# A change to a kernel

A Trainium2 kernel in Tile. Each change is traced through the code before it is run; then its result is given, and at the end why.

## The inputs

From the reference program:

~~~python
D_MODEL = 1024
BATCH = 1
SEQ = 512
DEPTH = 2
GRID_W = 64
CTX_LEN = 256
N_MIXERS = 2
N_ATTN_LAYERS = (DEPTH + N_MIXERS - 1) // N_MIXERS
N_RET_LAYERS = DEPTH // N_MIXERS
HEAD_DIM = 64
N_HEADS = D_MODEL // HEAD_DIM
N_KV_HEADS = N_HEADS // 4
GQA_GROUP = N_HEADS // N_KV_HEADS
WINDOW = 128
ATTN_BLOCK = 128
ATTN_PROJ = (N_HEADS + 2 * N_KV_HEADS) * HEAD_DIM
RET_HEADS = D_MODEL // 256
RET_QK_DIM = D_MODEL // RET_HEADS
RET_V_DIM = 2 * D_MODEL // RET_HEADS
RET_VWIDTH = 2 * D_MODEL
RET_CHUNK = 128
RET_PROJ = 2 * D_MODEL + 2 * RET_VWIDTH
D_FF = -(-8 * D_MODEL // (3 * 256)) * 256
ROPE_BASE = 10000.0
EPS = 1e-6
NEG_INF = -1e30
kernel_name = 'hybrid_swa_sink_retention_dit'
_drawn_inputs = setup_inputs
def setup_inputs(seed: int = 0) -> dict:
    key = jax.random.key(seed)
    ks = jax.random.split(key, 19)
    f32 = jnp.float32
    def nrm(k, shape, scale):
        return jax.random.normal(k, shape, f32) * scale
    gamma = 1.0 - 2.0 ** (-5.0 - np.arange(RET_HEADS))
    decay_init = jnp.asarray(np.log(gamma / (1.0 - gamma)), dtype=f32)
    return {
        'x': nrm(ks[0], (BATCH, SEQ, D_MODEL), 1.0),
        'c': nrm(ks[1], (BATCH, D_MODEL), 1.0),
        'ctx': nrm(ks[2], (BATCH, CTX_LEN, D_MODEL), 1.0),
        'c_ctx': nrm(ks[3], (D_MODEL,), 1.0),
        'ada_w': nrm(ks[4], (DEPTH, D_MODEL, 6 * D_MODEL), 0.5 * D_MODEL ** -0.5),
        'ada_b': nrm(ks[5], (DEPTH, 6 * D_MODEL), 0.02),
        'norm1_g': 1.0 + nrm(ks[6], (DEPTH, D_MODEL), 0.02),
        'norm2_g': 1.0 + nrm(ks[7], (DEPTH, D_MODEL), 0.02),
        'ffn_w_in': nrm(ks[8], (DEPTH, D_MODEL, 2 * D_FF), D_MODEL ** -0.5),
        'ffn_w_out': nrm(ks[9], (DEPTH, D_FF, D_MODEL), D_FF ** -0.5),
        'attn_w_qkv': nrm(ks[10], (N_ATTN_LAYERS, D_MODEL, ATTN_PROJ), D_MODEL ** -0.5),
        'attn_q_norm': 1.0 + nrm(ks[11], (N_ATTN_LAYERS, HEAD_DIM), 0.02),
        'attn_k_norm': 1.0 + nrm(ks[12], (N_ATTN_LAYERS, HEAD_DIM), 0.02),
        'attn_sink': nrm(ks[13], (N_ATTN_LAYERS, N_HEADS), 0.5),
        'attn_w_o': nrm(ks[14], (N_ATTN_LAYERS, N_HEADS * HEAD_DIM, D_MODEL), (N_HEADS * HEAD_DIM) ** -0.5),
        'ret_w_qkvg': nrm(ks[15], (N_RET_LAYERS, D_MODEL, RET_PROJ), D_MODEL ** -0.5),
        'ret_decay_logit': decay_init[None, None, :] + nrm(ks[16], (N_RET_LAYERS, 2, RET_HEADS), 0.01),
        'ret_gn_g': 1.0 + nrm(ks[17], (N_RET_LAYERS, RET_VWIDTH), 0.02),
        'ret_w_o': nrm(ks[18], (N_RET_LAYERS, RET_VWIDTH, D_MODEL), RET_VWIDTH ** -0.5),
    }
def setup_inputs(seed=0):
    import zlib
    import numpy as np
    out = dict(_drawn_inputs(seed))
    spreads = {}
    factors = {'norm1_g': 7.681,
     'norm2_g': 6.412,
     'attn_q_norm': 8.0,
     'attn_k_norm': 8.0,
     'attn_sink': 8.0,
     'ret_gn_g': 8.0}
    for name, (base, spread) in spreads.items():
        noise = np.random.default_rng([zlib.crc32(name.encode()), seed]).standard_normal(out[name].shape)
        drawn = base * np.exp(spread * noise) if base else spread * noise
        out[name] = jnp.asarray(drawn.astype(out[name].dtype))
    for name, factor in factors.items():
        out[name] = (out[name] * factor).astype(out[name].dtype)
    return out
~~~

## The kernel

This version passes the check below. Parts that the changes do not touch are left out, as marked.

~~~python
import math
from contextlib import ExitStack
import concourse.bass as bass
import concourse.tile as tile
from concourse import mybir
from concourse._compat import with_exitstack
F32 = mybir.dt.float32
F32R = mybir.dt.float32r
BF16 = mybir.dt.bfloat16
AF = mybir.ActivationFunctionType
ALU = mybir.AluOpType
P = 128
# ... lines 13 to 15 left out
SC = 256
# ... lines 17 to 42 left out
def dit_kernel(ctx, tc, xT, cT, crow, small, consts, masks, tabs0, tabs1, jtab, adaQ, adaN, adaT, wst, out):
    nc = tc.nc
    mult, add, sub = ALU.mult, ALU.add, ALU.subtract
# ... lines 46 to 50 left out
    rp = ctx.enter_context(tc.tile_pool(name="rp", bufs=1, reuse_waits="tile"))
    psJ = ctx.enter_context(tc.tile_pool(name="psJ", bufs=1, reuse_waits="tile", space=PSUM))
    def T(pool, cols, tag, bufs, dt=F32):
        return pool.tile([P, cols], dt, tag=tag, bufs=bufs, name=tag)
# ... lines 55 to 75 left out
    def after(ins, others):
        for o in others:
            tc.add_manual_dep(ins.ins, o.ins.name, order, reason="table set turn")
    def ln_exp_turn():
        pre = nc.scalar.preload_act_table_set("natural_log_exp_and_others")
        after(pre, turn["silu"])
        turn.update(pre=pre, lnexp=[], silu=[])
    def lnexp(*args, **kw):
        ins = nc.scalar.activation(*args, **kw)
        after(ins, [turn["pre"]])
        turn["lnexp"].append(ins)
        return ins
    def silu(out_, in_):
        ins = nc.scalar.activation(out_, in_, AF.Silu)
        after(ins, turn["silu"][:1] or turn["lnexp"])
        turn["silu"].append(ins)
# ... lines 92 to 102 left out
        bufs = own
# ... lines 104 to 109 left out
    def next_w(pool, own=2, raw=None, behind=(), low=()):
        raw = raw or w_raw()
        hi, lo = w_parts(pool, own)
        after(nc.scalar.copy(hi, raw), behind)
        after(nc.vector.tensor_tensor(lo, raw, hi, op=sub), low)
        return hi, lo
    def mm3(o, w, x, first, last, behind=()):
        whi, wlo = w
        xhi, xlo = x
        after(nc.tensor.matmul(o, whi, xhi, start=first, stop=False), behind)
# ... lines 120 to 124 left out
    def project_pair(ws, hs, os, between=None, at=2):
        for k in range(KT):
            for w, o in zip(ws, os):
                ins = mm3(o, (w[0][:, k * P:(k + 1) * P], w[1][:, k * P:(k + 1) * P]), hs[k], k == 0, k == KT - 1)
            if k == at and between:
                between([ins])
# ... lines 131 to 152 left out
    def neg_half_rstd(y, z, tot, count):
        first = lnexp(y, tot, AF.Ln, scale=1.0 / count, bias=eps)
        lnexp(y, y, AF.Exp, scale=-0.5)
        square = nc.scalar.activation(z, y, AF.Square, scale=0.5 / math.sqrt(count))
        nc.vector.scalar_tensor_tensor(z, tot, count * EPS, z, add, mult)
# ... lines 158 to 160 left out
    def add_square(s, k, t, c=slice(None), eng=nc.vector, tmp=t_sq, fresh=True):
# ... lines 162 to 166 left out
        ins = nc.scalar.activation(sq, t[:, c], AF.Square)
        eng.tensor_tensor(ssq[s][:, c], ssq[s][:, c], sq, op=add)
        return ins
    def rms(s, c=slice(None), bank=pj, behind=()):
        y = ssq[s][:, c]
        n = y.shape[1]
        tot = bank()[:, :n]
        after(nc.tensor.matmul(tot, ones, y, start=True, stop=True), behind)
        return neg_half_rstd(y, t_sq(n), tot, D)
# ... lines 176 to 185 left out
    def modulate(l, s, which, k, res, h, c=slice(None), t=None, behind=()):
# ... lines 187 to 189 left out
        after(nc.vector.scalar_tensor_tensor(t, res[k][:, c], acol[l, s, which][:, k:k + 1], y, mult, mult), behind)
# ... lines 191 to 199 left out
        return h, last
    def gated_add(s, l, part, d, o, res):
        return nc.vector.scalar_tensor_tensor(res[d], o, mods[l, s][:, part, d:d + 1], res[d], mult, add)
    def cond_rows(pool):
        cr = T(pool, 2048, "crow", 1)
        nc.sync.dma_start(cr, crow.broadcast_to([P, 2048]))
        for i in range(2):
            silu(cr[:, i * 1024:(i + 1) * 1024], cr[:, i * 1024:(i + 1) * 1024])
        return cr
    def ada_tile(l, part, d, streams, cr, behind, room, w=None):
        j = part * 8 + d
        if w is None:
            w = T(room, 1024, "adaw", 1 if l else 3)
        (nc.gpsimd if l else nc.sync).dma_start(w, adaT[l, j])
        for s in streams:
            junk = T(rp, 1024, "y0", 1, BF16) if l else T(room, 1024, "junk", 1, BF16)
            after(nc.vector.tensor_tensor_reduce(junk, w, cr[:, s * 1024:(s + 1) * 1024], 1.0,
                                                 sm_t[:, C_ADAB + l * 48 + j:C_ADAB + l * 48 + j + 1], mult, add,
                                                 mods[l, s][:, part, d:d + 1]), behind)
    A = ExitStack()
    psA = A.enter_context(tc.tile_pool(name="psA", bufs=1, reuse_waits="tile", space=PSUM))
    hpool[0] = A.enter_context(tc.tile_pool(name="hA", bufs=1, reuse_waits="tile", side="right"))
    pT = lambda: T(psA, 512, "pT", 2)
    pO = lambda: T(psA, 512, "pO", 1)
    def cond_columns(pool):
        t = T(pool, 256, "ccol", 1).rearrange("p (k c) -> p k c", c=32)
        nc.vector.memset(t, 0.0)
        silu(t[:, :, 0:2], sm_t[:, C_C:C_C + 16].rearrange("p (k s) -> p k s", s=2))
        return t
    ccol = cond_columns(hpool[0])
    ln_exp_turn()
    def unit_load(u):
        w = []
        for kk in range(4):
            w.append(T(st_p, 1024, "adan", 8))
            nc.sync.dma_start(w[kk], adaN[u, kk])
        return [t[:, a * 512:(a + 1) * 512] for t in w for a in range(2)]
    def ada_unit(u, w, bank=pT, ccol=ccol):
        part, d0 = u // 2, u % 2 * 4
        o = bank()[:, 0:P]
        for k in range(KT):
            for j in range(4):
                nc.tensor.matmul(o[32 * j:32 * j + 32, :], ccol[:, k, :], w[k][:, j * P:(j + 1) * P],
                                 start=k == 0, stop=k == KT - 1)
        rows = t_sq(P)
        nc.scalar.copy(rows, o)
        def finish():
            t = bank()[:, 0:P]
            nc.tensor.transpose(t, rows, ident)
            tv = t.rearrange("p (j c) -> p c j", c=32)
            for s in range(2):
                nc.vector.tensor_tensor(mods[0, s][:, part, d0:d0 + 4], tv[:, s, :],
                                        sm_t[:, C_ADAB + 4 * u:C_ADAB + 4 * u + 4], op=add)
        return finish
    def ada_quarter_load(q):
        w = [T(st_p, 1024, "adan", 8) for _ in range(4)]
        for i in (2, 3, 0, 1) if q == 0 else range(4):
            nc.sync.dma_start(w[i], adaQ[q, i // 2, i % 2])
        return w
    def quarter_product(o, w, part, ks):
        for k2 in ks:
            for j in range(4):
                k = 2 * k2 + j // 2
                c0 = (k % 4) * 256 + j % 2 * P
                nc.tensor.matmul(o[32 * j:32 * j + 32, part * P:(part + 1) * P], ccol[:, k, :],
                                 w[2 * part + k // 4][:, c0:c0 + P], start=k2 == 0, stop=k2 == 3)
    def quarter_columns(q, t, s, parts=(0, 1)):
        tv = t.rearrange("p (f h d c) -> p c h f d", f=2, h=2, d=2)
        bias = sm_t[:, C_ADAB:C_ADAB + 16].rearrange("p (f d) -> p f d", f=2)[:, :, 2 * q:2 * q + 2]
        f = slice(parts[0], parts[-1] + 1)
        col = mods[0, s][:, f, 2 * q:2 * q + 2]
        nc.vector.tensor_tensor(col, tv[:, s, 0, f], bias[:, f], op=add)
        nc.vector.tensor_tensor(col, tv[:, s, 1, f], col, op=add)
        if 1 in parts:
            fold_gain(0, s, 0, 2 * q, 2 * q + 2)
    def first_quarter(w, norm, fill):
        o, t = pT()[:, 0:256], pT()[:, 0:256]
        def turn(part, rows):
            nc.tensor.transpose(t[:, part * P:(part + 1) * P], rows, ident)
        quarter_product(o, w, 1, range(4))
# ... lines 280 to 287 stand in the diff
        turn(0, shifts)
        return lambda: quarter_columns(0, t, 0, (0,)), lambda: quarter_columns(0, t, 1)
    def ada_quarter(q, w, fill):
        o = pT()[:, 0:256]
        for part in range(2):
            quarter_product(o, w, part, range(4))
        rows = t_sq(256)
        nc.scalar.copy(rows, o)
        fill()
        t = pT()[:, 0:256]
        for part in range(2):
            nc.tensor.transpose(t[:, part * P:(part + 1) * P], rows[:, part * P:(part + 1) * P], ident)
        quarter_columns(q, t, 0)
        return lambda: quarter_columns(q, t, 1)
    AK = ExitStack()
    akv = AK.enter_context(tc.tile_pool(name="akv", bufs=1, reuse_waits="tile"))
    psS = ExitStack()
    ps_v = psS.enter_context(tc.tile_pool(name="psS", bufs=1, reuse_waits="tile", space=PSUM))
    St = ExitStack()
    st_p = St.enter_context(tc.tile_pool(name="st", bufs=1, reuse_waits="tile"))
    h, raw = [[], []], []
    quarters = [slice(256 * i, 256 * i + 256) for i in range(4)]
    HEAD, BACK = slice(0, 512), slice(512, 1024)
    def key_room():
        return [T(akv, 512, "k", 8) for _ in range(2)]
    def raw_cols(i, c):
        return raw[i][:, c] if i < 2 else raw[i][c.start // 512][:, c.start % 512:c.start % 512 + c.stop - c.start]
    def load_cols(i, c):
        nc.sync.dma_start(raw_cols(i, c), wst[wpos[0] + i][:, c])
    def high(i, c):
        nc.scalar.copy(wkv[i][0][:, c], raw_cols(i, c))
    def low(i, c):
        nc.vector.tensor_tensor(wkv[i][1][:, c], raw_cols(i, c), wkv[i][0][:, c], op=sub)
    res0 = [load_stream(0), None]
    nc.sync.dma_start(cst, consts)
    wq = [ada_quarter_load(0)]
    raw = [T(rp, 1024, "wraw", 2) for _ in range(2)]
    raw += [key_room(), key_room()]
    wkv = [(T(p, 1024, "whi", 2, F32R), T(p, 1024, "wlo", 2, F32R)) for p in (st_p, st_p, rp, rp)]
    load_cols(0, quarters[0])
    load_cols(1, quarters[0])
    load_cols(2, HEAD)
    res0[1] = load_stream(1, 0, 4)
    wq.append(ada_quarter_load(1))
    load_cols(0, quarters[1])
    load_cols(1, quarters[1])
    res0[1] += load_stream(1, 4)
    load_cols(2, BACK)
    load_cols(0, BACK)
    load_cols(1, BACK)
    wq.append(ada_quarter_load(2))
    load_cols(3, HEAD)
    load_cols(3, BACK)
    wq.append(ada_quarter_load(3))
    wpos[0] += 4
    rope0 = T(akv, 1024, "rope0", 1)
    nc.sync.dma_start(rope0.rearrange("p (a n) -> p a n", a=2), tabs0)
    mask = T(akv, NM * P, "mask", 1, BF16)
    mtmp = [t_hn(min(4, NM - i) * P) for i in range(0, NM, 4)]
    for i, mt in enumerate(mtmp):
        nc.sync.dma_start(mt, masks[:, 4 * i * P:4 * i * P + mt.shape[1]])
    q_raw = [key_room()]
    for i, c in enumerate((HEAD, BACK)):
        nc.sync.dma_start(q_raw[0][i], wst[wpos[0]][:, c])
    wpos[0] += 1
    wu = [unit_load(u) for u in UNITS[:2]]
    q_raw.append(w_raw())
    wu += [unit_load(u) for u in UNITS[2:]]
    kvx = [pj(), pj()]
    kvc = pO()
    kvv = [T(ps_v, 512, "kvv", 3) for _ in range(3)]
    def busy(n, k=0):
        nc.tensor.matmul(kvv[2][:, :n], ones, res0[0][k][:, :n], start=True, stop=True)
    def squares0(s, *ks):
        for k in ks:
            add_square(s, k, res0[s][k], tmp=(t_sq, lambda n: T(st_p, SC, "sc", 2)[:, :n])[s])
    def hidden0(s, *ks, between=(), early=()):
        y, ts = ssq[s], []
        for k in ks:
            if s == 1 and k == 0:
                off_grid(hpool[0], 48)
            h[s].append(h_tiles(s))
            if s == 1 and k == 0:
                off_grid(hpool[0], 16)
            ts.append(T(st_p, 512, "hs", 3)[:, :NTOK[s]])
            nc.vector.scalar_tensor_tensor(ts[-1], res0[s][k], acol[0, s, 0][:, k:k + 1], y, mult, mult)
            for b in early if k == ks[0] else ():
                b()
            nc.scalar.activation(h[s][k][0], ts[-1], AF.Identity, bias=mods[0, s][:, 0, k:k + 1])
        for b in between:
            b()
        for k, t in zip(ks, ts):
            nc.vector.scalar_tensor_tensor(h[s][k][1], t, mods[0, s][:, 0, k:k + 1], h[s][k][0], add, sub)
    def keys(s, q):
        steps = [(j, a, b) for j in range(2) for a, b in ((0, 0), (1, 0), (0, 1))]
        if s == 0:
            steps = [steps[i] for i in (0, 1, 3, 4, 2, 5)]
        for j, a, b in steps:
            o = kvx[j] if s == 0 else kvc[:, j * SC:(j + 1) * SC]
            for k in (2 * q, 2 * q + 1):
                last = nc.tensor.matmul(o, wkv[j][a][:, k * P:(k + 1) * P], h[s][k][b],
                                        start=k + a + b == 0 and (s == 0 or j == 0),
                                        stop=k == KT - 1 and b == 1, skip_group_check=s == 1)
        return last
    def values(s, q, tiles=None):
        first = None
        for t in tiles or ((0, 1, 2, 3), (4, 5))[s]:
            tok = slice((t - 4 * s) * P, (t - 4 * s) * P + P)
            o = kvv[t // 2][:, t % 2 * 256:t % 2 * 256 + 256]
            for k in (2 * q, 2 * q + 1):
                cs = slice((k % 4) * 256, (k % 4) * 256 + 256)
                (whi, wlo), (hi, lo) = wkv[2 + q // 2], h[s][k]
                for i, (a, b) in enumerate(((hi, whi), (hi, wlo), (lo, whi))):
                    ins = nc.tensor.matmul(o, a[:, tok], b[:, cs], start=k + i == 0 and t % 2 == 0,
                                           stop=k == KT - 1 and i == 2, skip_group_check=True)
                    first = first or ins
        return first
    def cut(w):
        return [tuple(t[:, k * P:(k + 1) * P] for t in w) for k in range(KT)]
    def key_room_w(raw=None, behind=()):
        if raw is None:
            raw = w_raw()
            raw = raw[:, 0:512], raw[:, 512:1024]
        hi, lo = [], []
        for c in range(2):
            hi.append(T(akv, 512, "k", 8, F32R))
            lo.append(T(akv, 512, "k", 8, F32R))
            after(nc.scalar.copy(hi[c], raw[c]), behind)
            nc.vector.tensor_tensor(lo[c], raw[c], hi[c], op=sub)
        return [(hi[k // 4][:, k % 4 * P:k % 4 * P + P], lo[k // 4][:, k % 4 * P:k % 4 * P + P]) for k in range(KT)]
    with tc.manual_schedule(engines={mybir.EngineType.PE, mybir.EngineType.DVE, mybir.EngineType.Activation}):
        squares0(0, *range(KT - 1))
        last_square = t_sq(SX)
        nc.scalar.activation(last_square, res0[0][KT - 1], AF.Square)
        for k in range(4):
            busy(SX, k)
        tot = pT()
        nc.tensor.matmul(tot, ones, last_square, start=True, stop=False)
        nc.tensor.matmul(tot, ones, ssq[0], start=False, stop=True)
        def first_fill():
            high(0, quarters[0])
            high(1, quarters[0])
            busy(SC)
        c0, c1 = first_quarter(wq[0], lambda: neg_half_rstd(ssq[0], t_sq(SX), tot, D), first_fill)
        busy(SX)
        hidden0(0, 0, 1, between=(lambda: low(0, quarters[0]), lambda: low(1, quarters[0])), early=(c0,))
        high(2, HEAD)
        c1()
        keys(0, 0)
        low(2, HEAD)
        squares0(1, 0, 1, 2, 3)
        values(0, 0, (0,))
        c1 = ada_quarter(1, wq[1], lambda: values(0, 0, (1,)))
        high(0, quarters[1])
        high(1, quarters[1])
        values(0, 0, (2, 3))
        hidden0(0, 2, 3, between=(lambda: low(0, quarters[1]), lambda: low(1, quarters[1])))
        c1()
        high(2, BACK)
        low(2, BACK)
        squares0(1, 4, 5, 6, 7)
        high(0, BACK)
        high(1, BACK)
        low(0, quarters[2])
        low(1, quarters[2])
        keys(0, 1)
        values(0, 1, (0, 1))
        c1 = ada_quarter(2, wq[2], lambda: values(0, 1, (2,)))
        hidden0(0, 4, 5)
        rms(1, bank=pT)
        values(0, 1, (3,))
        high(3, HEAD)
        low(3, HEAD)
        c1()
        keys(0, 2)
        hidden0(1, 0, 1)
        low(0, quarters[3])
        low(1, quarters[3])
        c1 = ada_quarter(3, wq[3], lambda: values(0, 2, (0,)))
        c1()
        hidden0(0, 6, 7)
        values(0, 2, (1, 2, 3))
        keys(1, 0)
        hidden0(1, 2, 3)
        high(3, BACK)
        end = ada_unit(UNITS[0], wu[0])
        keys(0, 3)
        end()
        hidden0(1, 4, 5)
        keys(1, 1)
        end = ada_unit(UNITS[1], wu[1])
        hidden0(1, 6, 7)
        low(3, BACK)
        keys(1, 2)
        end()
        last_key = keys(1, 3)
        q0_w = key_room_w(q_raw[0])
        for i, mt in enumerate(mtmp):
            nc.vector.tensor_copy(mask[:, 4 * i * P:4 * i * P + mt.shape[1]], mt)
    swap16 = [i + 16 if i < 16 else i - 16 for i in range(32)]
    kx, kc = {}, {}
    room = lambda: T(rp, 512, "res", 12)
    kn, ksq = ([room() for _ in range(3)] for _ in range(2))
    for a, b, o in zip(kn, ksq, (kvx[0], kvc, kvx[1])):
        nc.scalar.activation(b, o, AF.Square)
        nc.scalar.activation(a, o, AF.Identity, scale=qk_gain[:, 1:2])
    def rope_key(t):
        yy = room()
        nc.vector.stream_shuffle(yy, t, swap16)
        nc.vector.tensor_tensor(t, t, rope0[:, 0:512], op=mult)
        nc.vector.tensor_tensor(yy, yy, rope0[:, 512:1024], op=mult)
        nc.vector.tensor_tensor(t, t, yy, op=add)
    def key_factor(i, bank=pj):
        tot = bank()
        nc.tensor.matmul(tot, bd, ksq[i], start=True, stop=True)
        y = room()
        last = neg_half_rstd(y, ksq[i], tot, HD)
        nc.vector.tensor_tensor(kn[i], kn[i], y, op=mult)
        return last
    def key_parts(e, src, tag="k", bufs=8):
# ... lines 508 to 515 left out
    with tc.manual_schedule(engines={mybir.EngineType.PE}):
        after(values(0, 3), [last_key])
# ... lines 518 to 538 left out
        for t in range(6):
            v = T(akv, 256, "v", 6)
            nc.scalar.copy(v, kvv[t // 2][:, t % 2 * 256:t % 2 * 256 + 256])
# ... lines 542 to 546 left out
    def make_q(j, w=None, raw=None, behind=()):
# ... lines 548 to 578 left out
        def norms():
            tot = pj(12)
            for s, sq in enumerate(sqs):
                for b in range(NTOK[s] // P):
                    c = 8 * s + 2 * b
                    nc.tensor.matmul(tot[:, c:c + 2], sq[:, b * P:(b + 1) * P], bd[:, 0:P:64], start=True, stop=True)
            y, u, z = qs[:, 0], qs[:, 1], qs[:, 2]
            neg_half_rstd(y, z, tot, HD)
            nc.vector.scalar_tensor_tensor(u, tot, HD * EPS, y, add, mult)
# ... lines 588 to 598 left out
        def third():
            part(1, 3, KT)
            shape(1)
        return [first, second, third, norms]
# ... lines 603 to 612 left out
    class Block:
# ... lines 614 to 658 left out
        def turn(self, kis, heads, eng, behind=()):
            tp = pT()
            for i, (ki, hd) in enumerate((ki, hd) for ki in kis for hd in heads):
                ins = nc.tensor.transpose(tp[:, i * P:(i + 1) * P], self.pr[hd][:, ki * P:(ki + 1) * P], ident)
                if i == 0:
                    after(ins, behind)
# ... lines 665 to 679 left out
        def products(self, O, first, behind):
            for ki, t in enumerate(self.keys):
                vg = vt[t][:, self.g * HD:(self.g + 1) * HD]
                for e in range(2):
                    ins = nc.tensor.matmul(O[64 * e:64 * e + 64, :], vg, self.moving(ki, e), start=first and ki == 0,
                                           stop=ki == len(self.keys) - 1, skip_group_check=True)
                    if behind and ki == 0:
                        tc.add_manual_dep(ins.ins, behind.ins.name, run_dep, reason="value products in one run")
    def output(one, two):
        g, s, half = one.g, one.s, one.b // 2
        O = pO()
# ... lines 691 to 721 left out
    after(nc.scalar.activation(t1, dec, AF.Abs), [last_key])
# ... lines 723 to 744 left out
    def last_room_w():
        raw, lo = w_raw(), T(akv, 1024, "rope0", 1, F32R)
        hi = [T(akv, 512, "k", 8, F32R) for _ in range(2)]
        for c in range(2):
            cs = slice(512 * c, 512 * c + 512)
            after(nc.scalar.copy(hi[c], raw[:, cs]), copied[-1:])
            nc.vector.tensor_tensor(lo[:, cs], raw[:, cs], hi[c], op=sub)
        return [(hi[k // 4][:, k % 4 * P:k % 4 * P + P], lo[:, k * P:k * P + P]) for k in range(KT)]
    def out_part(s, d, k0, k1, bank=pj):
# ... lines 754 to 759 left out
        ins = gated_add(s, 0, 2, d, begun[s, d], streams[s][1])
        add_square(s, d, streams[s][1][d])
        return ins
# ... lines 763 to 769 left out
    def unit_half():
        u, c, w = halves.pop()
        part, o = u // 2, pT()[:, 0:P]
# ... lines 773 to 778 left out
        def finish():
            t = pT()[:, 0:P]
# ... lines 781 to 834 left out
    for s, d in WO_ORDER:
        out_part(s, d, 0, KT)
        if (s, d) == (1, 4):
            ln_exp_turn()
            scaled = rms(0, bank=pT)[1]
    A.close()
    def product(o, a, b, c0, first):
        for k in range(4):
            ws = slice(c0 + k * P, c0 + (k + 1) * P)
            (whi, wlo), (xhi, xlo) = (t[:, ws] for t in b), a(k)
            for i, (p, r) in enumerate(((whi, xhi), (wlo, xhi), (whi, xlo))):
                ins = nc.tensor.matmul(o, p, r, start=first and k + i == 0, stop=k == 3 and i == 2,
                                       skip_group_check=not first)
        return ins
# ... lines 849 to 878 left out
    def context_shape(behind):
        rms(1, behind=behind)
        for k in range(KT):
            for s, c in ((0, slice(0, SX)), (1, slice(SX, WIDE))):
# ... lines 883 to 886 left out
                after(nc.scalar.activation(t, t, AF.Identity, bias=mods[0, s][:, 3, k:k + 1]), shaped[min(k + 2, KT - 1)][:1])
# ... lines 888 to 928 left out
    def first_two(w, w1):
        a, ts = new_act(), []
        for i in range(2):
            X, Y = bank("X"), bank("Y")
# ... lines 933 to 936 left out
            if i == 0:
                ts.append(gate_half(w1[0], 0))
                w1.append(spare_w(context_scaled[3:4], context_scaled[3:4]))
        return a, plain(w1, ts)
# ... lines 941 to 947 left out
    def seven():
# ... lines 949 to 964 left out
        X, Y, Z = bank("X"), bank("Y"), bank("Z")
# ... lines 966 to 968 left out
        after(rounded[0], [nc.scalar.copy(c11, Y)])
# ... lines 970 to 986 left out
    def spare_w(behind=(), low=()):
        raw, w = w_raw(), (T(fp, 1024, "wraw", 1, F32R), T(fp, 1024, "adaw", 1, F32R))
        after(nc.scalar.copy(w[0], raw), behind)
        after(nc.vector.tensor_tensor(w[1], raw, w[0], op=sub), low)
        return w
    def token_room_w():
        raw, w = raw_turn(), ([], [])
        for c in range(2):
            hi, lo = (T(ep, 768, "aq", 8, F32R)[:, 0:512] for _ in range(2))
            src = raw[:, 512 * c:512 * c + 512]
            after(nc.scalar.copy(hi, src), copies[:1])
# ... lines 998 to 1009 left out
    def output(acts):
        nd = 1024 // (len(acts) * P)
        w = []
        for d in range(KT):
            if len(w) * nd <= d:
                w.append(next_w(fp, 1, raw_turn()))
            for s, res, c in streams:
                o = bank("Z")[:, 0:SC] if s else pj()
                out_products(o, w[d // nd], d % nd * P, acts, c, nd * P)
                ins = gated_add(s, 0, 5, d, o, res)
                if cr and s == 0 and d % 2:
                    ada_next(ins)
# ... lines 1022 to 1104 left out
    R = ExitStack()
    hS = H.enter_context(tc.tile_pool(name="hS", bufs=1, reuse_waits="tile", side="right"))
    psR = R.enter_context(tc.tile_pool(name="psR", bufs=1, reuse_waits="tile", space=PSUM))
    qw = R.enter_context(tc.tile_pool(name="qw", bufs=1, reuse_waits="tile"))
# ... lines 1109 to 1115 left out
    def chunk(i, own=False):
        raw = T(qw, 1024, "wx", 4) if own else T(rp, 1024, "wraw", 2)
        nc.sync.dma_start(raw, wst[i])
        return raw
    def split_chunk(raw, behind=(), low=()):
        hi, lo = w_parts(qp)
        after(nc.scalar.copy(hi, raw), behind)
        last_split[0] = nc.vector.tensor_tensor(lo, raw, hi, op=sub)
        after(last_split[0], low)
        return hi, lo
# ... lines 1126 to 1134 left out
    def token_sums(hm, part, sh2, sums, behind=()):
# ... lines 1136 to 1138 left out
        for k in range(4):
            t1, t2 = hm[k], hm[k + 4]
            after(nc.vector.scalar_tensor_tensor(t2[:, q2], t1[:, q2], sh2[:, k:k + 1], t2[:, q2], add, add), behind)
# ... lines 1142 to 1151 left out
    quarter_of = operands(first_quarters, h_sum)
    def latent_norm(ks, half, behind=()):
        b, y, c = mods[1, 0], ssq[0], HALVES[half]
        for k in ks:
# ... lines 1156 to 1158 left out
            after(nc.vector.scalar_tensor_tensor(t, xr[k][:, c], acol[1, 0, 0][:, k:k + 1], y[:, c], mult, mult), behind)
# ... lines 1160 to 1171 left out
    def product_q(o, a, w, first):
        for k in range(4):
            xhi, xlo = a(k)
            for e in range(2):
                ws = slice(k * 256 + e * P, k * 256 + e * P + P)
                for i, (p, r) in enumerate(((w[0], xhi), (w[1], xhi), (w[0], xlo))):
                    ins = nc.tensor.matmul(o[:, e * SC:(e + 1) * SC], p[:, ws], r, start=first and k + e + i == 0,
                                           stop=k == 3 and i == 2, skip_group_check=True)
        return ins
    def product_v(os, a, w, first, tiles=(0, 1)):
        for t in tiles:
            o = os[t]
            tok = slice(t * P, t * P + P)
            for k in range(4):
                whi, wlo = (p[:, k % 2 * 512:k % 2 * 512 + 512] for p in w[k // 2])
                xhi, xlo = (x[:, tok] for x in a(k))
                for i, (p, r) in enumerate(((xhi, whi), (xhi, wlo), (xlo, whi))):
                    ins = nc.tensor.matmul(o, p, r, start=first and k + i == 0, stop=k == 3 and i == 2,
                                           skip_group_check=not first)
        return ins
# ... lines 1192 to 1202 left out
    def strips(hd, behind=(), pieces=None):
# ... lines 1204 to 1207 left out
        dx, dcx, dt_ = T(qa, 896, "dx", 1), T(qa, 640, "dcx", 1), t_hn(256)
        after(lnexp(dx[:, 512:896], jt[:, 128:512], AF.Exp, scale=lf), behind)
        lnexp(dx[:, 0:384], jt[:, 0:384], AF.Exp, scale=nlb, bias=dcol[:, 2, hd:hd + 1])
        lnexp(dt_[:, 0:128], jt[:, 640:768], AF.Exp, scale=lf)
        lnexp(dt_[:, 128:256], jt[:, 768:896], AF.Exp, scale=lb)
        nc.vector.tensor_tensor(dt_, dt_, jt[:, 896:1152], op=mult)
        nc.vector.tensor_tensor(dx[:, 384:512], dt_[:, 0:128], dt_[:, 128:256], op=add)
        lnexp(dcx, jt[:, 0:640], AF.Exp, scale=lf, bias=dcol[:, 0, hd:hd + 1])
        for c in (slice(0, 320), slice(320, 640)):
            e = (t_hn if pieces is None else t_sq)(320)
            lnexp(e, jt[:, c], AF.Exp, scale=nlb, bias=dcol[:, 1, hd:hd + 1])
            if pieces is None:
                nc.vector.tensor_tensor(dcx[:, c], dcx[:, c], e, op=add)
            else:
                pieces.append((dcx[:, c], e))
        return dx, dcx
    def rope_tables():
        t = T(qp, 1152, "rj", 1)[:, 0:1024]
        nc.sync.dma_start(t.rearrange("p (a n) -> p a n", a=2), tabs1)
        return t[:, 0:512], t[:, 512:1024]
    def first_weights_v(hd):
        return [split_chunk(chunk(chunk_base + 16 * hd + 4 + i)) for i in range(2)]
    def values_first(w):
        Y = [W4("Z"), W4("Z")]
        ins = product_v(Y, quarter_of("11"), w, True, (0,))
        product_v(Y, quarter_of("11"), w, True, (1,))
        vt = [T(rp, 512, "res", 12) for _ in range(4)]
        for t in range(2):
            nc.scalar.copy(vt[t], Y[t])
        return w, Y, vt, ins
    def context_values(w):
        c = [pj(), pj()]
        product_v(c, context_half(0), w, True)
        return c
    latent_norm(range(4), 0)
    b11 = first_weights_v(0)
    latent_norm(range(4, KT), 0, [last_split[0]])
    normed = context_norm()
    b11, Yv, vt, ins = values_first(b11)
    rms(0, HALVES[1], bank=pj, behind=[ins])
    for hd in range(RH):
        bq = chunk_base + 16 * hd
        bv, bg = bq + 4, bq + 8
        def other_values():
            b21 = [split_chunk(chunk(bv + i)) for i in (2, 3)]
            Xv = [W4("X"), W4("X")]
            product_v(Xv, quarter_of("12"), b21, True)
            for t in range(2):
                nc.vector.tensor_tensor(vt[t], vt[t], Xv[t], op=add)
            c = cv if hd else context_values(b11)
            product_v(c, context_half(1), b21, False)
            vt.extend((T(rp, 512, "y0", 1), T(qp, 512, "vc", 1)))
            for t in range(2):
                nc.scalar.copy(vt[4 + t], c[t])
        if hd == 0:
            other_values()
        k11, k21 = split_chunk(chunk(bq)), split_chunk(chunk(bq + 1))
        if hd == 0:
            latent_norm(range(KT), 1)
            sums = token_sums(hm, 0, T(qp, 64, "sh2", 1), h_sum, [normed])
            pieces = []
            dx, dcx = strips(0, [sums], pieces)
        cos1, sin1 = rope_tables()
        Y, X, kc = W4("Y"), W4("X"), W4("X")
        kt, qt = [[T(qa, 512, "gate", 4) for _ in range(2)] for _ in range(2)]
        halves = lambda o: enumerate((o[:, 0:SC], o[:, SC:2 * SC]))
        product_q(Y, quarter_of("11"), k11, True)
        for e, o in halves(Y):
            nc.scalar.copy(kt[e][:, HALVES[0]], o)
        product_q(X, quarter_of("12"), k21, True)
        for e, o in halves(X):
            nc.vector.tensor_tensor(kt[e][:, HALVES[0]], kt[e][:, HALVES[0]], o, op=add)
        product_q(kc, context_half(0), k11, True)
        product_q(kc, context_half(1), k21, False)
        kch = []
        for e, o in halves(kc):
            kk = T(qp, 512, "rkc", 2, F32R)
            split(o, kk[:, 0:SC], kk[:, SC:])
            kch.append((kk[:, 0:SC], kk[:, SC:]))
        q12, q22, k11, k21 = chunk(bq + 2, True), chunk(bq + 3, True), chunk(bq), chunk(bq + 1, True)
# ... lines 1288 to 1296 stand in the diff
        Y2 = W4("Y")
        product_q(Y, quarter_of(2), w2, False)
        for e, o in halves(Y):
            turned_q = nc.scalar.copy(qt[e][:, HALVES[0]], o)
        w4 = split_chunk(k21, [] if hd else [turned_q])
        if not hd:
            for t, e in pieces:
                after(nc.vector.tensor_tensor(t, t, e, op=add), last_split)
        product_q(Y2, quarter_of(1), w1, True)
        for e, o in halves(Y2):
            nc.scalar.copy(qt[e][:, HALVES[1]], o)
        product_q(Y, quarter_of(3), w3, False)
        for e, o in halves(Y):
            nc.vector.tensor_tensor(qt[e][:, HALVES[1]], qt[e][:, HALVES[1]], o, op=add)
        product_q(Y2, quarter_of(4), w22, False)
        for e, o in halves(Y2):
            nc.vector.tensor_tensor(qt[e][:, HALVES[0]], qt[e][:, HALVES[0]], o, op=add)
        product_q(Y, quarter_of("22"), w4, False)
        for e, o in halves(Y):
            nc.scalar.copy(kt[e][:, HALVES[1]], o)
        qh = rope_pair(qt, cos1, sin1)
        if hd:
            other_values()
        g12, w2, w4 = [], [], []
        v11 = []
        for i in range(2):
            g12.append(chunk(bg + i, True))
            g22 = chunk(bg + 2 + i)
            v11.append(chunk(bv + i, True))
            after(nc.vector.tensor_tensor(g12[i], g22, g12[i], op=sub), [] if hd else first_sum)
            nc.vector.tensor_tensor(v11[i], g12[i], v11[i], op=add)
            w2.append(split_chunk(v11[i]))
        parted = last_split[:]
        w3 = [split_chunk(g) for g in g12]
        for i in range(2):
            v21 = chunk(bv + 2 + i)
            after(nc.vector.tensor_tensor(v21, v21, v11[i], op=sub), parted)
            w4.append(split_chunk(v21))
        gate = [T(qa, 512, "gate", 4) for _ in range(4)]
        if hd:
            kh = rope_pair(kt, cos1, sin1)
        else:
            gate[2:4], vt[2:4] = vt[2:4], gate[2:4]
# ... lines 1340 to 1346 stand in the diff
            product_v(Yv, quarter_of("22"), w4, False, (t,))
            nc.scalar.copy(vt[2 + t], Yv[t])
        last_values(0)
        ov = [W4("X"), W4("X"), W4("Y"), W4("Y")]
        decayed = []
        def scores(m):
            s = 0 if m < 4 else 1
            mm = m - 4 * s
            tok = slice(mm * P, mm * P + P)
            v = T(qw, 1024, "wx", 4, F32R)
            split(vt[m], v[:, 0:512], v[:, 512:])
            so = pj()
            kk = turned_k[0] if s == 0 else kch
# ... lines 1360 to 1366 stand in the diff
            dec_ap = dx[:, 384 - 128 * mm:896 - 128 * mm] if s == 0 else dcx[:, 128 - 128 * mm:640 - 128 * mm]
            nc.vector.scalar_tensor_tensor(sd, so, 1.0 / 16.0, dec_ap, mult, mult)
            ss = T(qw, 1024, "wx", 4, F32R)
            decayed.append(split(sd, ss[:, 0:512], ss[:, 512:]))
            return (v[:, 0:512], v[:, 512:]), (ss[:, 0:512], ss[:, 512:])
        def accumulate(i, v, sc):
            for n in range(4):
                ns = slice(n * P, n * P + P)
                nc.tensor.matmul(ov[n], sc[0][:, ns], v[0], start=i == 0, stop=False)
                nc.tensor.matmul(ov[n], sc[0][:, ns], v[1], start=False, stop=False)
                nc.tensor.matmul(ov[n], sc[1][:, ns], v[0], start=False, stop=i == 5)
        chunks = (0, 1, 2, 3, 4, 5) if hd else (4, 5, 0, 1, 2, 3)
        turned_k = [kh if hd else None]
        pend = scores(chunks[0])
        if not hd:
            turned_k[0] = rope_pair(kt, cos1, sin1)
        last_values(1)
        for i in range(1, 6):
            cur = scores(chunks[i])
            accumulate(i - 1, *pend)
            pend = cur
        accumulate(5, *pend)
        w1 = []
        for i in range(2):
            g, v = chunk(bg + i), chunk(bv + i)
            after(nc.vector.tensor_tensor(g, g, v, op=sub), decayed[1:1 + i])
            w1.append(split_chunk(g))
        w22 = [split_chunk(chunk(bg + 2 + i), decayed[2 + i:3 + i]) for i in range(2)]
        Zg = [W4("Z"), W4("Z")]
        last = hd == RH - 1
        product_v(Zg, quarter_of(1), w1, True)
        for t in range(2):
            nc.vector.tensor_tensor(gate[2 + t], gate[2 + t], Zg[t], op=add)
        product_v(Zg, quarter_of(4), w22, False, (0,))
        if hd:
            ln_exp_turn()
        small_t = T(rp, 256, "y1", 1)
        mv = small_t[:, 0:64]
        mean, var = mv[:, 0:8:2], mv[:, 1:8:2]
        r, z = mv[:, 8:12], mv[:, 12:16]
        for n in range(4):
            bst = small_t[:, 64 + 16 * n:70 + 16 * n]
            nc.vector.bn_stats(bst, ov[n])
            nc.vector.bn_aggr(mv[:, 2 * n:2 * n + 2], bst)
        lnexp(r, var, AF.Ln, bias=eps)
        lnexp(r, r, AF.Exp, scale=-0.5)
        nc.vector.tensor_tensor(z, r, r, op=mult)
        nc.vector.scalar_tensor_tensor(z, var, EPS, z, add, mult)
        nc.vector.tensor_scalar(z, z, -0.5, 1.5, op0=mult, op1=add)
        nc.vector.tensor_tensor(r, r, z, op=mult)
        for n in (2, 3, 0, 1):
            nc.vector.tensor_scalar(ov[n], ov[n], mv[:, 2 * n:2 * n + 1], r[:, n:n + 1], op0=sub, op1=mult)
        if not last:
            dx, dcx = strips(hd + 1)
        def gated(n):
            silu(gate[n], gate[n])
            return nc.vector.tensor_tensor(gate[n], ov[n], gate[n], op=mult)
        tps = []
        yt = [(t_qk(), t_qk()) for _ in range(4)]
        def transposes(i):
            if last:
                a, b = W4("XY"[i]), W4("XY"[i])
                tps[:] = [t[:, c] for t in (a, b) for c in HALVES]
            elif not tps:
                tps.extend((W4("X"), W4("X"), W4("Y"), W4("Y")))
            for n in (2 * i, 2 * i + 1):
                c0 = (n - 2 * i if last else n) * P
                for e in range(4):
                    nc.tensor.transpose(tps[e][:, c0:c0 + P], gate[n][:, e * P:(e + 1) * P], ident)
        def turned(c):
            for e, (hi, lo) in enumerate(yt):
                gn = sm_t[:, C_GN + hd * 4 + e:C_GN + hd * 4 + e + 1]
                t = tps[e] if last else tps[e][:, c]
                high = nc.scalar.activation(hi[:, c], t, AF.Identity, scale=gn)
                low = nc.vector.scalar_tensor_tensor(lo[:, c], t, gn, hi[:, c], mult, sub)
            return high, low
        gated(2)
        gated(3)
        if last:
            transposes(1)
            rows = turned(HALVES[1])
        product_v(Zg, quarter_of(4), w22, False, (1,))
        for t in range(2):
            after(nc.vector.tensor_tensor(gate[t], gate[t], Zg[t], op=add), rows[1:1 + t] if last else ())
            last_gate = gated(t)
        if not last:
            b11, Yv, vt, ins = values_first(first_weights_v(hd + 1))
# ... lines 1454 to 1477 left out
        def first_weights(room, behind=(), low=()):
# ... lines 1479 to 1481 left out
            after(nc.scalar.copy(hi, raw), behind)
            after(nc.vector.tensor_tensor(lo, raw, hi, op=sub), low)
        wx_parts = lambda: (T(qw, 1024, "wx", 4, F32R), T(qw, 1024, "wx", 4, F32R))
# ... lines 1485 to 1493 left out
        for i, c in ((0, HALVES[1]), (1, HALVES[0])):
            for d in range(KT):
                ins = out_tile(d, c, "XY" if i else "jZ")
# ... lines 1497 to 1504 left out
                if i == 1 and d > 1:
                    done.append(second_norm(d - 2, HALVES[1], [ins]))
                if i == 1 and d > 3:
                    after(ins, done[d - 4:d - 3])
# ... lines 1509 to 1551 left out
    def seven(added, behind=()):
# ... lines 1553 to 1556 left out
        after(nc.scalar.copy(b11[0], g), behind)
        after(nc.vector.tensor_tensor(b11[1], g, b11[0], op=sub), behind)
        split(u[:, 512:1024], *b22)
        quarter_sums(g, u)
        after(split(u, *b32), added[0:1])
        after(split(g, *b14), added[1:2])
        X, Y, Z = (T(psF, 512, n, 2)[:, 0:SC] for n in "XYZ")
# ... lines 1564 to 1655 left out
    for hd in range(RH):
# ... lines 1657 to 1726 left out
def kernel(**inputs):
# ... lines 1728 to 1733 left out
    for name, a in arrs.items():
        arrays[f"in_{name}_dram"] = a
        args.append(nc.dram_tensor(f"in_{name}_dram", a.shape, mybir.dt.from_np(a.dtype),
                                   kind="ExternalInput").ap())
    args.append(nc.dram_tensor("out_0_dram", (P, KT, SX), F32, kind="ExternalOutput").ap())
# ... lines 1739 to 1743 left out
~~~

## The check

Each version is built for the chip and then run in the instruction-level simulator with its race detector on. The run must end, and the outputs must be finite and agree with the reference within bounds. A version can fail by a data race, a semaphore race, a deadlock, NaN or inf, wrong values, a read of memory that it has not written, or a refusal by the build. The simulator fills memory that was never written with NaN and refuses most reads of bytes that still belong to an earlier tile. Tile gives a tile its slot at its first write; tiles of one tag take their slots in the order in which the code first writes them, while other ready work may be reordered; a deadlock over slots is found when the kernel is built.

## Change 1, to the kernel above

~~~diff
--- before.py
+++ after.py
@@ -280,8 +280,8 @@
         scales, shifts = (T(st_p, SC, "sc", 2)[:, :P] for _ in range(2))
         nc.vector.tensor_copy(scales, o[:, P:])
         turn(1, scales)
+        quarter_columns(0, t, 0, (1,))
         norm()
-        quarter_columns(0, t, 0, (1,))
         quarter_product(o, w, 0, range(4))
         nc.scalar.copy(shifts, o[:, 0:P])
         fill()
@@ -1288,9 +1288,15 @@
         nc.vector.tensor_tensor(q12, q22, q12, op=sub)
         nc.vector.tensor_tensor(k11, q12, k11, op=add)
         w2 = split_chunk(k11)
-        nc.vector.tensor_tensor(k21, k21, k11, op=sub)
-        nc.vector.tensor_tensor(k11, q22, k11, op=sub)
-        w1 = split_chunk(k11)
+        if hd:
+            nc.vector.tensor_tensor(k21, k21, k11, op=sub)
+            nc.vector.tensor_tensor(k11, q22, k11, op=sub)
+            w1 = split_chunk(k11)
+        else:
+            k22 = T(qw, 1024, "wx", 4)
+            ins = nc.vector.tensor_tensor(k22, q22, k11, op=sub)
+            after(nc.vector.tensor_tensor(k21, k21, k11, op=sub), [ins])
+            w1 = split_chunk(k22)
         first_sum = last_split[:]
         sums_end = [] if hd else first_sum
         w3, w22 = split_chunk(q12, sums_end, sums_end), split_chunk(q22, sums_end, sums_end)
@@ -1340,7 +1346,7 @@
         product_v(Yv, quarter_of(2), w2, False)
         for t in range(2):
             nc.scalar.copy(gate[t], Yv[t])
-        product_v(Yv, quarter_of(3), w3, False)
+        third = product_v(Yv, quarter_of(3), w3, False)
         for t in range(2):
             nc.scalar.copy(gate[2 + t], Yv[t])
         def last_values(t):
@@ -1360,7 +1366,7 @@
             for i in range(2):
                 khi, klo = kk[i]
                 qhi, qlo = qh[i]
-                nc.tensor.matmul(so, khi[:, tok], qhi, start=i == 0, stop=False)
+                after(nc.tensor.matmul(so, khi[:, tok], qhi, start=i == 0, stop=False), [third])
                 nc.tensor.matmul(so, khi[:, tok], qlo, start=False, stop=False)
                 nc.tensor.matmul(so, klo[:, tok], qhi, start=False, stop=i == 1)
             sd = t_hn(SX)
~~~

### Trace

1. The diff, hunk by hunk.
 - Hunk 1: in `first_quarter`, `quarter_columns(0, t, 0, (1,))` moves ahead of `norm()`. It touches the `t` PSUM tile (tag "pT"), `mods[0, 0]` and whatever `fold_gain` writes.
 - Hunk 2: for `hd == 0`, the difference `q22 - k11` goes to a new tile `k22` of tag "wx" (4 slots, pool `qw`), the `k21` update gets an edge behind it, and `w1` is split from `k22`.
 - Hunk 3: the last matmul of `product_v(Yv, quarter_of(3), w3, False)` is named `third`.
 - Hunk 4: the first score matmul of each `i` gets an order edge behind `third`.

2. Hunk 1, values. `quarter_columns` with `parts=(1,)` reads `tv[:, s, 0, f]` and `tv[:, s, 1, f]` with `f = slice(1, 2)`, so only columns 128..255 of `t`. Those are written by `turn(1, scales)` just above. The result goes to `mods[0, 0][:, 1, 0:2]`, then `fold_gain(0, 0, 0, 0, 2)`, whose body is left out. `norm()` works on `ssq[0]`, a `t_sq` tile and `tot`. On the printed lines neither uses the other's values, so the arithmetic is unaffected.

3. Hunk 1, PSUM slots. Question: which tiles of tag "pT" are alive here? `pT = lambda: T(psA, 512, "pT", 2)` gives two slots of 512 fp32 columns, one 2 KiB bank each, which is the bank size the Trainium skill gives under "PSUM — Partial Sum Buffer". The first writes come in this order:
 - `tot = pT()`, written by `nc.tensor.matmul(tot, ones, last_square, start=True, stop=False)` before `first_quarter` is called: slot 0.
 - `o` in `o, t = pT()[:, 0:256], pT()[:, 0:256]`, first written by `quarter_product(o, w, 1, range(4))`: slot 1.
 - `t`, first written by the transpose in `turn(1, scales)`: a third tile, so it needs slot 0 or slot 1 back.

4. Can `t` get the slot of `o`? After `turn(1, scales)`, `o` is still written by `quarter_product(o, w, 0, range(4))` and read by `nc.scalar.copy(shifts, o[:, 0:P])`. Both stand later in the code, and the product stands behind the transpose on PE. So `o` is not free when `t` is first written. Only the slot of `tot` remains.

5. When is `tot` released? The call is `first_quarter(wq[0], lambda: neg_half_rstd(ssq[0], t_sq(SX), tot, D), first_fill)`. Inside, `tot` is read by `lnexp(y, tot, AF.Ln, ...)` on ScalarE and by `nc.vector.scalar_tensor_tensor(z, tot, count * EPS, z, add, mult)` on VectorE. That VectorE read is issued only when `norm()` runs, so the transpose into `t` cannot start before that VectorE instruction has finished.

6. Order on VectorE. All of this runs inside `with tc.manual_schedule(engines={... PE, ... DVE, ... Activation})`, so these three engines keep the order of the code. The overview page of the Trainium skill says each engine has its own instruction stream, and the PSUM page calls the VectorE queue strict FIFO.
 - Before: VectorE has `tensor_copy(scales, ...)`, then the `norm` instructions including the read of `tot`, then `quarter_columns`. PE stops at the transpose until `tot` is read. `norm` needs no PE work that is still behind the transpose, because both `tot` matmuls stand earlier. The chain opens.
 - After: VectorE has `tensor_copy(scales, ...)`, then `tensor_tensor(col, tv[:, s, 0, f], ...)`, its second add and the fold, and only then the `norm` instructions.

7. Following the new order by hand. `quarter_columns` waits for the transpose into `t`. The transpose waits for the slot of `tot`. The slot waits for `scalar_tensor_tensor(z, tot, ...)`. That instruction is behind `quarter_columns` on the same VectorE queue. The cycle is closed: VectorE add, PE transpose, release of `tot`, VectorE read of `tot`, VectorE add.
 Could another free slot break it? The tag has two, and the only other holder is `o`, closed in step 4. Could scheduling break it? The block fixes the order of both PE and VectorE, and moving ScalarE's Ln earlier would not remove the VectorE read. No race over `t`'s bytes can occur first, because `t` never gets its bytes.

8. Hunk 2, slots. At `hd == 0` the "wx" tiles in order of first write are `q12`, `q22`, `k21` (DMA loads with `own=True`) and `k22`: four tiles in four slots, so `k22` finds room as far as the printed lines show. The next one is `g12[0]`, which needs one slot back. `k22` is last read by the split `w1 = split_chunk(k22)`, which needs no later "wx" tile. No cycle appears here.

9. Hunk 2, values. `k21 - k11` and `q22 - k11` use the same `k11` as before, since `k11` is no longer overwritten. `w1` gets the split of the same difference. All operands are fp32 in SBUF on VectorE and legal. The reused name `ins` is set again by `values_first` at the end of the head, since `hd == 0` is not the last head. The edge to `k21` joins two VectorE instructions in code order. Harmless.

10. Hunks 3 and 4. `product_v` returns its last `ins`, so `third` exists before `scores` is called. Could `third` need anything from `scores`? It needs `w3` (from `g12`, ahead of the score tiles in tag "wx") and the copies of `Yv` into `gate[0]` and `gate[1]`. Those two tiles need "gate" slots, which `rope_pair(qt, cos1, sin1)` earlier gives back at head 0. The late `rope_pair(kt, ...)` is needed only by `vt[2]` and `vt[3]`, whose copies come after `third`. So the edge only holds the score matmuls in code order. The body of `rope_pair` is left out and is not relied on.

11. Weighing. Hunks 2 to 4 hold on the printed lines. Hunk 1 makes a circular wait over the two "pT" slots that does not depend on data or timing: the read that frees `tot` is placed behind the consumer of the tile that needs `tot`'s slot, on an engine whose order is fixed. It should be found when the kernel is built, before any value is computed. The remaining doubt is whether `fold_gain` or the builder's slot handling hides some escape, which the printed lines do not suggest. The forecast is a deadlock.

Verdict before the run: it deadlocks (chance of passing: 4 in 100).

### Result

The version deadlocked.

~~~text
DeadlockException: Deadlock detected!
Tile pT_275 (needed by I-295, InstMatmult from kernel.py::278) is waiting for a slot of tag 'pT' (without tag= or offset=, a tile's tag is its name) of pool 'psA' (bufs=2); all of that tag's slots are held by pT_271, pT_274.
Tile adan_176 (needed by I-180, InstDMACopy from kernel.py::257) is waiting for a slot of tag 'adan' (without tag= or offset=, a tile's tag is its name) of pool 'st' (bufs=8); all of that tag's slots are held by adan_128, adan_129, adan_157, adan_158, adan_159, adan_160, adan_174, adan_175.
Tile wraw_219 (needed by I-220, InstDMACopy from kernel.py::99) is waiting for a slot of tag 'wraw' (without tag= or offset=, a tile's tag is its name) of pool 'rp' (bufs=2); all of that tag's slots are held by wraw_136, wraw_137.
If the tiles on a line above must be live at the same time, raise bufs= for their tag or give some of them another tag.
  line 1745, in kernel: with tile.TileContext(nc) as tc:
~~~

## Trying a fix

Step 7 found it. The waiting pT_275 is `t`, first written by the transpose at line 278; the holders pT_271 and pT_274 are `tot` and `o`, filling bufs=2. The adan_176 and wraw_219 lines are likely loads stalled behind this cycle. The repair must give `t` a slot that needs no read in `norm()`.

~~~diff
--- before.py
+++ after.py
@@ -274,5 +274,5 @@
             fold_gain(0, s, 0, 2 * q, 2 * q + 2)
     def first_quarter(w, norm, fill):
-        o, t = pT()[:, 0:256], pT()[:, 0:256]
+        o, t = pT()[:, 0:256], pO()[:, 0:256]
         def turn(part, rows):
             nc.tensor.transpose(t[:, part * P:(part + 1) * P], rows, ident)
~~~

Tag "pO" has one slot, and `kvc` first writes it in `keys(1, 0)`, after the last read of `t` in the first `c1()`. So the transpose no longer waits for `tot`, and the early `quarter_columns` stays. `kvc` is created before `t` but written after it; the slot follows the write. The first context key product has start=True, so old written-bits are cleared. The remaining risk is a left-out use of "pO" or a fault in hunks 2 to 4 that the deadlock hid. Chance of passing: 84 in 100.

The patched version passed the check.

The run confirms that giving `t` the "pO" slot removes the deadlock; the patched version was not run on a chip. It cures the fault and keeps the early `quarter_columns`. It gives up the free "pO" slot until the first `c1()` has read `t`. The "must give `t` a slot" above is too strong: putting `quarter_columns(0, t, 0, (1,))` back behind `norm()` would end the cycle too, but would take back the reorder of hunk 1. No run tested hunks 2 to 4 alone.

## Why change 1 failed

The deciding rule is a fixed order meeting a full tag: `manual_schedule` keeps PE and DVE in code order, and a tile takes its slot at its first write. Before the change, `norm()` stood ahead of `quarter_columns(0, t, 0, (1,))`, so DVE read `tot` and freed its slot without needing anything from `t`.

The "adan" holders fit this: the part 1 product has used `w[2]` and `w[3]`, and the blocked part 0 product still needs `w[0]` and `w[1]`.

On a chip. The build stops while the instructions are being ordered, so no program exists and nothing reaches a chip.

The trace in hindsight. Steps 4 to 7 decided it, and they hold.

Step 10's "needed only by `vt[2]` and `vt[3]`" holds for the "gate" slots alone: by `kk = turned_k[0] if s == 0 else kch`, the scores of chunks 0 to 3 need the late `rope_pair(kt, ...)` too, though `third` does not. Step 10's "earlier gives back at head 0" rests on the unprinted body of `rope_pair`, though the step says that body is not relied on.

The result settles the doubt about `fold_gain` or slot handling offering an escape: there was none. The patched version keeps the edits cleared in steps 8 to 10 and passes the check with them.

To carry over. When a consumer is moved earlier on an engine with a fixed order, list the slots of the tag its source tile needs, and check that the release of the slot the tile will get does not wait, directly or through another engine, for an instruction now behind the consumer.
